# A change to a kernel

A Trainium2 kernel in raw Bass. Each change is traced through the code before it is run; then its result is given, and at the end why.

## The inputs

From the reference program:

~~~python
D_MODEL = 1024
BATCH = 1
SEQ = 256
DEPTH = 2
DEC_BATCH = 8
DEC_SEQ = 4
PAST_LEN = 2048
PAGE_SIZE = 128
D_MIX = D_MODEL
GROUP_W = D_MIX // 4
H_A = 4
HD_A = GROUP_W // H_A
CONV_W = 4
LRU_C = 8.0
H_B = 4
DK_B = GROUP_W // H_B
DV_B = GROUP_W // H_B
H_C = 4
DK_C = GROUP_W // H_C
DV_C = GROUP_W // H_C
H_D = 4
DK_D = GROUP_W // H_D
DV_D = GROUP_W // H_D
CHUNK = 64
ROPE_BASE = 10000.0
D_FF = 2816
N_EXPERTS = 8
TOP_K = 2
D_FF_EXPERT = 1408
N_DENSE = (DEPTH + 1) // 2
N_MOE = DEPTH // 2
ALPHA = (2.0 * DEPTH) ** 0.25
BETA = (8.0 * DEPTH) ** -0.25
LN_EPS = 1e-5
HEAD_EPS = 1e-6
NEG_BIG = -1e30
LB_FLOOR = 1e-30
PROJ_SIZES = (GROUP_W, GROUP_W,
              H_B * DK_B, H_B * DK_B, H_B * DV_B, H_B * DV_B, H_B, H_B,
              H_C * DK_C, H_C * DK_C, H_C * DV_C, H_C * DV_C,
              H_D * DK_D, H_D * DK_D, H_D * DV_D, H_D * DV_D)
D_IN = sum(PROJ_SIZES)
kernel_name = 'hybrid_rglru_mlstm_retnet_hgrn2_decode_step'
~~~

The reference program's inputs, by name, type and shape:

~~~text
x_prompt: float32 [1, 256, 1024]
x_sample: float32 [8, 4, 1024]
state_rglru_h: float32 [2, 8, 256]
state_rglru_conv: float32 [2, 8, 3, 256]
state_mlstm_C: float32 [2, 8, 4, 64, 64]
state_mlstm_n: float32 [2, 8, 4, 64]
state_mlstm_m: float32 [2, 8, 4]
state_ret_S: float32 [2, 8, 4, 64, 64]
state_hgrn_S: float32 [2, 8, 4, 64, 64]
w_in: float32 [2, 1024, 3592]
w_out: float32 [2, 1024, 1024]
ln_mix_g: float32 [2, 1024]
ln_mix_b: float32 [2, 1024]
ln_ffn_g: float32 [2, 1024]
ln_ffn_b: float32 [2, 1024]
conv_w: float32 [2, 4, 256]
conv_b: float32 [2, 256]
lru_wr: float32 [2, 4, 64, 64]
lru_br: float32 [2, 256]
lru_wi: float32 [2, 4, 64, 64]
lru_bi: float32 [2, 256]
lru_lambda: float32 [2, 256]
mlstm_bi: float32 [2, 4]
mlstm_bf: float32 [2, 4]
mlstm_norm_g: float32 [2, 256]
ret_norm_g: float32 [2, 256]
hgrn_lb: float32 [2, 256]
hgrn_norm_g: float32 [2, 256]
ffn_w1: float32 [1, 1024, 2816]
ffn_w3: float32 [1, 1024, 2816]
ffn_w2: float32 [1, 2816, 1024]
moe_router: float32 [1, 1024, 8]
moe_router_b: float32 [1, 8]
moe_w1: float32 [1, 8, 1024, 1408]
moe_w3: float32 [1, 8, 1024, 1408]
moe_w2: float32 [1, 8, 1408, 1024]
~~~

## The kernel

This version passes the check below. Parts that the changes do not touch are left out, as marked.

~~~python
from contextlib import ExitStack
import numpy as np
import concourse.bass as bass
from concourse import mybir
F32 = mybir.dt.float32
U32 = mybir.dt.uint32
ALU = mybir.AluOpType
ACT = mybir.ActivationFunctionType
AX_X = mybir.AxisListType.X
P = 128
D, KT = 1024, 8
SEQ, NB, DSEQ = 256, 8, 4
NS = NB * DSEQ
T = SEQ + NS
DEPTH, GW, NH, HD = 2, 256, 4, 64
PAST = 2048
D_FF, NE, D_FE = 2816, 8, 1408
# ... lines 18 to 38 left out
SEVEN_GROUPS = ((0, 2), (2, 5), (5, 7))
CAP, NG, GT = 96, 3, 32
HALVES = slice(0, P), slice(P, T)
TH = T // 2
TOKEN_HALVES = slice(0, TH), slice(TH, T)
LN_HALVES = TOKEN_HALVES, HALVES, HALVES[::-1]
ROWS_ORDER = (1, 0, 2)
NUP, KH, KD = 11, KT // 2, 11
HALF_OUT, HALF_DOWN = 6, 5
# ... lines 48 to 54 stand in the diff
W1_AT = (0, 1, 9, 10, 11, 12, 13, 14)
W3_AT = (2, 3, 4, 15, 5, 6, 7, 8)
STORES = 3 * 2 + 2
HR = P // NH
VEC = {}
for _name, _rows in (("ln_mix_g", 16), ("ln_mix_b", 16), ("ln_ffn_g", 16), ("ln_ffn_b", 16), ("conv_w", 16),
                     ("conv_b", 4), ("lru_br", 4), ("lru_bi", 4), ("lru_lambda", 4), ("mlstm_norm_g", 4),
                     ("ret_norm_g", 4), ("hgrn_norm_g", 4), ("hgrn_lb", 4)):
# ... lines 63 to 75 left out
x_sum ln_mean_ps ln_sq ln_fold ln_var_ps ln_xc ln_sd ln_xn z_xc dve_chain
y_stored lgp_ps lgp_done logits_ps first_xe xtk_ps xtk_done flag_ready lg_ready xg_zeroed small_zeroed sel_done pos_ps count_ps places_done oh_ready oh_ps
idx_ready gate_exp x_sent xgt_in_0 xgt_in_1 xe_done d_x d_x_ps u1_step u3_step u3_last ht_done dn_step
moe_s moe_h y_ev y_last y_sent gh_ready gh_ps gt_ready comb_ps base_ready sample_in z_total zs_ps glo_in_0 glo_in_1 glo_in_2 ln_room dl_step ghi_in_0 ghi_in_1 ghi_in_2 ln_rows_in z_sq z_sd y_rows gate_row d_up
# ... lines 80 to 115 left out
def shape_tables():
    parts, where, at = [], {}, 0
    def put(name, a):
        nonlocal at
# ... lines 120 to 123 left out
        where[name] = (at, a.shape[0], a.shape[1:])
        parts.append(flat)
        at += flat.shape[1]
# ... lines 127 to 130 left out
    put("slot0", np.ones((P, 1)) * (CAP * np.arange(NE))[None])
# ... lines 132 to 135 left out
    half = HD // 2
    put("room", np.zeros((P, P)))
    pos = np.concatenate([np.arange(SEQ), PAST + np.tile(np.arange(DSEQ), NB)]).astype(np.float32)
    inv = (np.float32(10000.0) ** (-np.arange(half, dtype=np.float32) / np.float32(half))).astype(np.float32)
    ang = (pos[None, :] * inv[:, None]).astype(np.float32)
    rows = r % HD % half
    put("cos", np.cos(ang.astype(np.float64))[rows])
    put("sin", np.sin(ang.astype(np.float64))[rows] * np.where(r % HD < half, -1.0, 1.0)[:, None])
# ... lines 144 to 175 left out
    put("slots", np.ones((P, 1)) * np.arange(CAP)[None])
    put("tokmean", (r[:, None] % GT == r[None] % GT) / D)
    return np.ascontiguousarray(np.concatenate(parts, 1)), where
def decoder_kernel(nc, A, out, tab, where):
    with ExitStack() as ctx:
        def sb(name, shape):
            return ctx.enter_context(nc.sbuf_tensor(name, shape, F32))
        S = {n: ctx.enter_context(nc.semaphore(n)) for n in SEMAPHORES}
# ... lines 184 to 214 left out
        w2_last = [ctx.enter_context(nc.semaphore(f"w2_last_{j}")) for j in range(NCH)]
        w2_full = [ctx.enter_context(nc.semaphore(f"w2_full_{j}")) for j in range(NCH)]
        UP = sb("up_slots", [P, 11, 2048])
        OV = sb("overlay", [P, 11264])
        TB = sb("tables", [P, tab.shape[1]])
# ... lines 220 to 222 left out
        MB = sb("mix_or_moe", [P, 8588])
# ... lines 224 to 226 left out
        SM = sb("small", [P, 600])
        LC = sb("layer_consts", [P, 16])
        PS = ctx.enter_context(nc.psum_tensor("ps", [P, 8, 512], F32))
        def tb(name):
            at, rows, shape = where[name]
            n = int(np.prod(shape))
            a = TB[0:rows, at:at + n]
            if len(shape) == 2:
                a = a.rearrange("p (a b) -> p a b", a=shape[0])
            return a
        def cut(buf, at, *shape):
            a = buf[:, at:at + int(np.prod(shape))]
            if len(shape) == 2:
                a = a.rearrange("p (a b) -> p a b", a=shape[0])
            if len(shape) == 3:
                a = a.rearrange("p (a b c) -> p a b c", a=shape[0], b=shape[1])
            if len(shape) == 4:
                a = a.rearrange("p (a b c d) -> p a b c d", a=shape[0], b=shape[1], c=shape[2])
            return a
        VE, STC, GB, M0, RW, RB = (CO_[:, at:at + n] for at, n in COLS.values())
# ... lines 247 to 249 left out
        ident = tb("ident")
        onesc = tb("ones")
# ... lines 252 to 255 left out
        SQS = [cut(OV, at * T, KT, T) for at in (0, NPT, 0)]
        XS, RSTD, SDEV = (cut(OV, at * T, 1, T)[:, 0] for at in (25, 26, 27))
# ... lines 258 to 262 left out
        VT = cut(MB, 0, 3, 6 * P + NH)
        KTK = cut(MB, 2316, 2, 3, 2 * P)
        S0 = cut(MB, 3852, 3, 2 * NB * HD)
        WT = cut(MB, 6924, NH, WS)
        VALUES_AT = ((0, HD + 1), (NH * (HD + 1), HD), (NH * (HD + 1) + 2 * P, HD))
        UPF = UP[:, :, :].rearrange("p a b -> p (a b)")
# ... lines 269 to 273 left out
        W2ALL = cut(OV, 0, FT, D)
        W2 = [W2ALL[:, i] for i in range(FT)]
        W2_PARTS = ((0, 3), (3, 6), (6, 9), (9, FT))
        XE = [cut(MB, 768 * i, KT, CAP) for i in range(2)]
        XGT = [cut(MB, 1536 + 768 * i, NG, D // NCH) for i in range(2)]
        HID = [cut(MB, 3584 + NG * CH * i, NG, CH) for i in range(2)]
        free_tb, late_tb = where["before"][0], where["gatesel"][0]
        XTK = cut(TB, free_tb + NG * CO, 3, D)
        YB = cut(TB, free_tb, NG, CO)
        HT = cut(TB, free_tb + 3 * D + NG * CO, NG, FT, GT)
        GLO, GHI = cut(OV, 0, 3, D), cut(OV, 3 * D, 3, D)
# ... lines 285 to 293 stand in the diff
        sil_d = cut(TB, free_tb + NG * CO + 3 * D, 2, T)
        YE = cut(TB, free_tb + NG * CO, KT, T)
        GROW = TB[0:NE, free_tb + NG * CO + 3 * D + 2 * T:free_tb + NG * CO + 3 * D + 3 * T]
        vec = {name: VE[:, at:at + n] for name, (at, n) in VEC.items()}
        def slot(s):
            return UP[:, s, :].rearrange("p (k n) -> p k n", k=8)
        TU = cut(OV, NPT * T, 4, KH, TH)
        UPSUM = [[cut(UPF, 8 * 2048 + 3072 * h + 1024 * i, 2, KH, P) for i in range(3)] for h in range(2)]
        UPB = [UP[:, s:s + 2, :].rearrange("p j (k n) -> p j k n", n=256) for s, _ in UP_SLOTS]
# ... lines 303 to 305 left out
        TD = [cut(MB, 0, KD, TH), cut(MB, KD * TH, KD, TH), None, cut(MB, 6924, KD, TH)]
        T3D = [cut(MB, 2 * KD * TH, 2, TH), cut(MB, 2 * KD * TH + 2 * TH, 2, TH)]
# ... lines 308 to 312 left out
        BLOCKS = [[cut(UPF, at + 512 * j, KH, P) for j in range(7)] for at in SEVEN_AT]
        SEVEN_OUT = [cut(UPF, at, n, TH) for at, n in ((6 * 2048 + 9530, 2), (3584, 3), (6 * 2048 + 9818, 2))]
# ... lines 315 to 328 left out
        rotmp = cut(MB, 6924, 2, T), cut(MB, 6924 + 576, 2, T)
# ... lines 330 to 349 left out
        CHOICE, ROW = (SM[:, at:at + 6].rearrange("p (n t) -> p n t", n=2) for at in (216, 222))
        E2, G1, G2, FIRST, GDIF, GLOW, GHIGH = (SM[:, 228 + 3 * i:231 + 3 * i] for i in range(7))
        ZSUM, ZMEAN, ZSQ, ZSD, HIGH, GEARLY, HLAST = (SM[:, 249 + 3 * i:252 + 3 * i] for i in range(7))
# ... lines 353 to 355 left out
        XG = nc.dram_tensor("expert_tokens", (NE * CAP, D), F32, kind="Internal").ap()
        YG = nc.dram_tensor("expert_rows", (NE * CAP, D), F32, kind="Internal").ap()
# ... lines 358 to 366 left out
        def values_of(kind, rows, t):
            at, step = VALUES_AT[kind]
            return VT[rows, t, at:at + NH * step].rearrange("p (h v) -> p h v", v=step)[:, :, 0:HD]
# ... lines 370 to 372 left out
        def _(sp):
            def x_half_in(i):
                k = slice(4 * i, 4 * i + 4)
# ... lines 376 to 380 left out
            def down_in(m):
                for j, s in enumerate(DOWN_SLOTS[m % 2]):
# ... lines 383 to 470 left out
            def last_down_weights():
                rows = w2[NE - 1].rearrange("(p i) d -> p i d", i=FT)
                wide = UPF[:, 9 * D_FE:9 * D_FE + 8 * D].rearrange("p (i d) -> p i d", d=D)
                pair = UPF[:, 0:2 * D].rearrange("p (i d) -> p i d", d=D)
# ... lines 475 to 480 left out
                sp.dma_start(pair, rows[:, 9:FT, :]).then_inc(w2_last[3], 16)
                sp.wait_ge(S["dn_step"], FT * (NE - 1))
                sp.dma_start(W2ALL[:, 7:8, :], rows[:, 8:9, :]).then_inc(w2_last[2], 16)
            def down_weights(e):
                rows = w2[e].rearrange("(p i) d -> p i d", i=FT)
                for j, (i, end) in enumerate(W2_PARTS):
                    sp.wait_ge(S["dn_step"], FT * (e - 1) + end)
# ... lines 488 to 491 left out
            def first_down_part(j):
                i, end = W2_PARTS[j]
                sp.dma_start(W2ALL[:, i:end, :], w2[0].rearrange("(p i) d -> p i d", i=FT)[:, i:end, :]).then_inc(w2_full[j], 16)
# ... lines 495 to 521 left out
            for c in range(NCH):
                sp.dma_start(ZLAST[GT * c:GT * c + GT, :], XTK[0:NS, 2, CO * c:CO * c + CO]).then_inc(S["sample_in"], 16)
# ... lines 524 to 529 left out
            for c in range(NCH):
                sp.dma_start(ys[:, CO * c:CO * c + CO], ZLAST[GT * c:GT * c + GT, :]).then_inc(S["y_stored"], 16)
            sp.wait_ge(S["y_stored"], 16 * (2 + NCH))
        @block.gpsimd
        def _(pool):
# ... lines 535 to 551 left out
            for l in range(DEPTH):
# ... lines 553 to 566 left out
                def values(vm, kind):
                    pool.tensor_tensor(
                        vm.rearrange("p (b v) -> p b v", b=NB), SAMPLE_VALUES[kind].unsqueeze(1).to_broadcast([P, NB, HD]),
                        tb("batchmask").unsqueeze(2).to_broadcast([P, NB, HD]), ALU.mult).then_inc(S["vm_ready"], 1)
                pool.wait_ge(*mark("ml_ac", "vt", l))
                values(VM_ML, 0)
                if l == 0:
                    for e in range(NE):
                        pool.dma_start(XG[CAP * e:CAP * e + CAP, :], tab[0:CAP, 0:D]).then_inc(S["xg_zeroed"], 16)
# ... lines 576 to 607 left out
            def expert_tokens(e):
                src = XG[CAP * e:CAP * e + CAP, :].rearrange("(g t) (q n) -> q t g n", g=NG, q=NCH)
                for q in range(NCH):
                    pool.dma_start(XGT[e % 2][GT * q:GT * q + GT], src[q]).then_inc(S[f"xgt_in_{e % 2}"], 16)
# ... lines 612 to 617 left out
            for i, name in enumerate(("ln_ffn_g", "ln_ffn_b")):
                pool.dma_start(LNROWS[:, i], A[name][1:2, :].to_broadcast([P, D])).then_inc(S["ln_rows_in"], 16)
# ... lines 620 to 633 left out
        def _(pe):
            def mm(o, lhsT, rhs, start=True, stop=True):
                return pe.matmul(o, lhsT, rhs, start=start, stop=stop)
            def tr(o, src, k):
                return pe.transpose(o, src, ident[0:k, 0:k])
# ... lines 639 to 641 left out
            def mean(q, h, evicted, count):
# ... lines 643 to 649 left out
                mm(PS[:, 6, c], tb("lnmean"), X[:, 7, c], False, True).then_inc(S["ln_mean_ps"], 1)
# ... lines 651 to 665 left out
            def mix(l):
# ... lines 667 to 681 left out
                def proj_tile(i, *cols):
                    cols = cols or (slice(0, T),)
# ... lines 684 to 694 left out
                def seven(q, start, end):
# ... lines 696 to 699 left out
                    for j in range(start, end):
                        g = 0 if j < 2 else 1 if j < 5 else 2
                        at = j - SEVEN_GROUPS[g][0]
# ... lines 703 to 843 left out
                def value(kind):
                    at, step = VALUES_AT[kind]
# ... lines 846 to 903 left out
                if l == 0:
# ... lines 905 to 909 left out
                    for h, sem in enumerate((S["first_panel_in"], full[0])):
# ... lines 911 to 1095 left out
            for l in range(DEPTH):
# ... lines 1097 to 1106 left out
                for part in ((0, 1, 6, 7, 4, 5), (2, 3)):
                    for b in range(2):
                        for n, k in enumerate(part):
                            if b == 0 and n % 2 == 0:
                                pe.wait_ge(S["mixed"], 4 * l + (n // 2 + 1 if len(part) > 2 else 4))
# ... lines 1112 to 1290 left out
            def x_rows(t, i):
                n = P if t < 2 else NS
                for k in range(4 * i, 4 * i + 4):
                    last = tr(PS[0:n, 2 + 2 * t + i, (k % 4) * P:(k % 4) * P + P], X[:, k, t * P:t * P + n], P)
# ... lines 1295 to 1299 left out
            for k in range(KT):
                if k % 4 == 0:
                    pe.wait_ge(S["ln_sq"], 4 * 2 + 2 + k // 4 + 1)
                last = mm(PS[:, 7, c], tb("lnmean"), SQS[2][:, k, c], k == 0, k == KT - 1)
# ... lines 1304 to 1320 left out
            for t in range(3):
                n = P if t < 2 else NS
                last = mm(PS[0:n, 0, t * NE:t * NE + NE], LGP[:, t * P:t * P + n], tb("groupsum"))
# ... lines 1324 to 1331 left out
            mm(PS[:, 0, 0:3 * NE], tb("before"), sel, True, False)
# ... lines 1333 to 1339 left out
            def first_tokens():
                pe.wait_ge(S["xtk_done"], 6)
                for g in range(NG):
                    for t in range(3):
# ... lines 1344 to 1346 left out
                        for q in range(NCH):
                            last = mm(PS[GT * q:GT * q + GT, 5 + g, 0:CO], OH[0:n, t, GT * g:GT * g + GT],
                                      XTK[0:n, t, CO * q:CO * q + CO], t == 0, t == 2)
                    last.then_inc(S["oh_ps"], 1)
            def up_product(e, k, w, g, bank):
                for j in range(NCH):
                    last = mm(PS[GT * j:GT * j + GT, bank, 0:CH], XE[e % 2][:, k, GT * g:GT * g + GT],
                              w[k][:, CH * j:CH * j + CH], k == 0, k == KT - 1)
                return last
            def up_step(e, k, w, sem, step, banks):
                if k % 2 == 0:
                    pe.wait_ge(sem[k // 2], 16 * (e + 1))
                for g in range(NG):
                    if e == 1 and step is S["u1_step"] and k == 0 and g == 2:
                        pe.wait_ge(S["moe_h"], 1)
# ... lines 1362 to 1374 left out
            def w2_part(e, j):
                return (w2_full[j], 16 * (e + 1)) if e < NE - 1 else (w2_last[j], 32 if j == 2 else 16)
            def down(e, first_bank):
                pe.wait_ge(S["ht_done"], NG * (e + 1))
                for i in range(FT):
                    if i % 3 == 0:
                        pe.wait_ge(*w2_part(e, i // 3))
                    for g in range(NG):
                        for c in range(NCH):
                            last = mm(PS[GT * c:GT * c + GT, first_bank + g, 0:CO], HT[:, g, i],
                                      W2[i][:, CO * c:CO * c + CO], i == 0, i == FT - 1)
                    last.then_inc(S["dn_step"], 1)
            def last_slots():
# ... lines 1388 to 1396 stand in the diff
                    for k in range(KT):
                        if g == 0 and k % 2 == 0:
                            pe.wait_ge(w3_full[k // 2], 16 * NE)
                        for j in range(NCH):
# ... lines 1401 to 1434 stand in the diff
            def sample_sums():
                for i, col in enumerate((ZSUM, ZSQ)):
                    pe.wait_ge(S["z_total"], i + 1)
                    mm(PS[:, 7, CO + i:CO + i + 1], tb("tokmean"), col[:, 2:3]).then_inc(S["zs_ps"], 1)
            with pe.If(sparse):
                pe.sem_inc(S["ln_room"], 1)
                first_up()
                for e in range(NE):
                    a, b = (0, 3) if e % 2 == 0 else (3, 0)
                    if e:
                        pe.wait_ge(S["xe_done"], e + 1)
                        if e >= 2:
                            pe.wait_ge(S["moe_h"], NG * e)
# ... lines 1448 to 1456 left out
                    for k in range(KT):
                        if k == 0 and e == 1:
                            pe.wait_ge(S["moe_h"], NG)
                        if k == 0 and e >= 2:
                            pe.wait_ge(S["y_ev"], NG * (e - 1))
                        up_step(e, k, W3, w3_full, S["u3_step"], range(b, b + NG))
                    if e:
                        pe.wait_ge(S["moe_s"], NG * (e + 1))
# ... lines 1465 to 1472 stand in the diff
                for t in range(3):
                    n = P if t < 2 else NS
                    last = tr(PS[0:NE, 0, t * P:t * P + n], GTOK[0:n, t], n)
                last.then_inc(S["d_gate_ps"], 1)
                pe.sem_inc(S["first_xe"], 1)
                pe.sem_inc(S["xe_done"], 1)
                for e in range(1, NE):
                    pe.wait_ge(S[f"xgt_in_{e % 2}"], 64 * ((e + 1) // 2))
                    pe.sem_inc(S["xe_done"], 1)
                pe.wait_ge(S["xtk_done"], 6)
                for t in range(3):
                    n = P if t < 2 else NS
                    for k in range(KT):
                        last = tr(PS[:, 1 + 2 * t + k // 4, (k % 4) * P:(k % 4) * P + n], XTK[0:n, t, k::KT], n)
                last.then_inc(S["d_x_ps"], 1)
                pe.wait_ge(S["d_x"], 1)
                for e in range(NE):
                    if e:
                        pe.wait_ge(S["moe_h"], FT * e)
                    mm(PS[:, 0, 0:T], ident[0:NE, e:e + 1].to_broadcast([NE, P]), GROW).then_inc(S["d_gate_ps"], 1)
# ... lines 1493 to 1495 left out
                    for i in range(FT):
                        if i >= 2:
                            pe.wait_ge(S["moe_h"], FT * e + i - 1)
                        for half, w in enumerate((W1, W3)):
                            for k in range(KT):
                                last = mm(PS[:, 1 + 2 * (i % 2) + half, 0:T], w[k][:, i::FT], X[:, k],
                                          k == 0, k == KT - 1)
                        last.then_inc(S["d_up"], 1)
                    pe.wait_ge(S["d_up"], FT * e + FT)
                    pe.sem_inc(S["u1_step"], KT)
                    pe.sem_inc(S["u3_step"], KT)
                    pe.wait_ge(S["moe_h"], FT * e + FT)
                    for j in range(NCH):
                        pe.wait_ge(*w2_part(e, j))
                    w2 = W2LAST if e == NE - 1 else W2
                    for m in range(KT):
                        if m >= 2 or e:
                            pe.wait_ge(S["d_ye"], 1 + KT * e + max(m - 1, 0))
                        for i in range(FT):
                            last = mm(PS[:, 5 + m % 2, 0:T], w2[i][:, m * P:m * P + P], hid_d[:, i], i == 0, i == FT - 1)
                        last.then_inc(S["d_dn"], 1)
                    pe.wait_ge(S["d_dn"], KT * e + KT)
                    pe.sem_inc(S["dn_step"], FT)
                pe.wait_ge(S["d_ye"], 1 + KT * NE)
                for t in range(3):
                    n = P if t < 2 else NS
                    for k in range(KT):
                        last = tr(PS[0:n, 2 * t + k // 4, (k % 4) * P:(k % 4) * P + P], YE[:, k, t * P:t * P + n], P)
# ... lines 1524 to 1527 left out
        def _(act):
            def f(o, i, fn, **kw):
                return act.activation(o, i, fn, **kw)
# ... lines 1531 to 1554 left out
            def mix(l):
# ... lines 1556 to 1559 left out
                def tile(i):
                    n = ORDER[i // 2] + i % 2
                    act.wait_ge(S["in_ps"], N_IN * l + dense(i) + 1)
                    f(proj[:, n], PS[:, 3 if l and i == 2 else i % 2, 0:T], ACT.Copy).then_inc(S["in_ev"], 1)
                def seven(q, g):
# ... lines 1565 to 1568 left out
                    f(SEVEN_OUT[g], PS[:, (3 * q + g) % 2, 0:n * TH].rearrange("p (n t) -> p n t", n=n), ACT.Copy
# ... lines 1570 to 1583 left out
                def values(bank, kind, name):
                    need(name.replace("_ac", "_ps"), "vt")
                    at, step = VALUES_AT[kind]
                    dst = VT[:, 0:2, at:at + NH * step].rearrange("p t (h v) -> p t h v", v=step)[:, :, :, 0:HD]
                    f(dst, PS[:, bank, :].rearrange("p (t h v) -> p t h v", t=2, h=NH), ACT.Copy)
                    f(values_of(kind, slice(0, NS), 2), PS[0:NS, bank + 1, 0:256].rearrange("p (h v) -> p h v", h=NH), ACT.Copy)
                    end(f(SAMPLE_VALUES[kind], PS[:, bank + 1, 256:256 + HD], ACT.Copy), name, "vt")
# ... lines 1591 to 1707 left out
            def up_s1(n):
# ... lines 1709 to 1711 left out
                ffn_done(f(S1B[n % 2], PS[:, 2 * (n % 2):2 * (n % 2) + 2, 0:TH], ACT.Copy), "ffn_ac", "s1", n)
            def x_rows(t):
                n = P if t < 2 else NS
                for i in range(2):
                    act.wait_ge(S["xtk_ps"], 2 * ROWS_ORDER.index(t) + i + 1)
                    f(XTK[0:n, t, 512 * i:512 * i + 512], PS[0:n, 2 + 2 * t + i, :], ACT.Copy
                      ).then_inc(S["xtk_done"], 1)
            for l in range(DEPTH):
# ... lines 1720 to 1737 left out
                if l == 0:
                    def up_s5(n):
# ... lines 1740 to 1742 left out
                        ffn_done(f(S5B, PS[:, 6:8, 0:TH], ACT.Copy), "ffn_ac", "s5", n)
# ... lines 1744 to 1778 left out
            def last_norm():
                for t in range(2):
                    act.wait_ge(S["z_xc"], t + 1)
                    f(GHI[:, t], XTK[:, t], ACT.Square, bias=ZMEAN[:, t:t + 1], accum_out=ZSQ[:, t:t + 1]).then_inc(S["z_sq"], 1)
                    act.wait_ge(S["z_sq"], t + 1)
                    f(ZSD[:, t:t + 1], ZSQ[:, t:t + 1], ACT.Sqrt, scale=1.0 / D, bias=LN_EPS).then_inc(S["z_sd"], 1)
                act.wait_ge(S["z_xc"], 3)
                f(GHI[:, 2, 0:CO], ZLAST, ACT.Square, bias=ZMEAN[:, 2:3], accum_out=ZSQ[:, 2:3]).then_inc(S["z_total"], 1)
                act.wait_ge(S["zs_ps"], 2)
                f(ZSD[:, 2:3], PS[:, 7, CO + 1:CO + 2], ACT.Sqrt, bias=LN_EPS).then_inc(S["z_sd"], 1)
            with act.If(sparse):
# ... lines 1790 to 1793 left out
                def rows_out(e):
                    act.wait_ge(S["dn_step"], FT * (e + 1))
                    if e:
                        act.wait_ge(S["y_sent"], 64 * e)
                    for g in range(NG):
                        f(YB[:, g], PS[:, (0 if e == NE - 2 else 3 * ((e + 1) % 2)) + g, 0:CO], ACT.Copy).then_inc(S["y_ev"], 1)
                    act.wait_ge(S["y_ev"], NG * (e + 1))
                    dst = YG[CAP * e:CAP * e + CAP, :].rearrange("(g t) (c n) -> c t g n", g=NG, c=NCH)
                    for c in range(NCH):
                        act.dma_start(dst[c], YB[GT * c:GT * c + GT, :, :]).then_inc(S["y_sent"], 16)
                silu(0)
                for e in range(1, NE):
# ... lines 1806 to 1814 stand in the diff
                    for i in range(FT):
                        act.wait_ge(S["d_up"], FT * e + i + 1)
                        if e or i >= 2:
                            act.wait_ge(S["moe_h"], FT * e + max(i - 1, 0))
                        f(sil_d[:, i % 2], PS[:, 1 + 2 * (i % 2), 0:T], ACT.Silu).then_inc(S["moe_s"], 1)
                act.wait_ge(S["d_ye"], 1 + KT * NE)
                act.sem_inc(S["y_sent"], 64 * (NE - 1))
                last_norm()
        @block.vector
        def _(v):
            chain = [0]
            def link(ins):
                chain[0] += 1
                ins.then_inc(S["dve_chain"], 1)
                v.wait_ge(S["dve_chain"], chain[0])
# ... lines 1830 to 1832 left out
            tt, ts, stt, cp = v.tensor_tensor, v.tensor_scalar, v.scalar_tensor_tensor, v.tensor_copy
# ... lines 1834 to 1840 left out
            link(stt(t0, lam, -1.0, lam, M, MX))
# ... lines 1842 to 1867 left out
            def decay_const():
                link(tt(pl, pl, z, M))
                link(ts(t0, lam, -1.0, 0.0, M, MX))
                link(stt(t0, pl, 2.0, t0, M, AD))
# ... lines 1872 to 1875 left out
            def residual(m, c, bank, evicted):
                x2 = X[:, 2 * m:2 * m + 2, c]
                stt(x2, x2, ALPHA, PS[:, bank:bank + 2, c], M, AD).then_inc(evicted, 1)
# ... lines 1879 to 1889 left out
            def center(q, h):
# ... lines 1891 to 1893 left out
                for i in range(2):
                    x4 = X[:, 4 * i:4 * i + 4, c]
                    tt(x4, x4, PS[:, 6, c].unsqueeze(1).to_broadcast([P, 4, n]), SU).then_inc(S["ln_xc"], 1)
# ... lines 1897 to 1906 left out
            def scale_tiles(q, l, h, g, tiles):
                c = LN_HALVES[q][h]
                for k in tiles:
                    stt(X[:, k, c], X[:, k, c], vec[g][:, KT * l + k:KT * l + k + 1], RSTD[:, c], M, M
# ... lines 1911 to 1914 left out
            def mix(l):
# ... lines 1916 to 1924 left out
                def gate_bias():
# ... lines 1926 to 1928 left out
                    end(stt(rtmp, rlf, -1.0, rlf, M, MX), "gate_dv", "abs")
                def gate_rows():
                    need("gate_ac", "ln")
                    link(stt(rlf, rlf, 0.0, rtmp, MN, SU))
                    v.tensor_tensor_scan(rb, tb("keep256"), rlf, 0.0, M, AD)
                    link(cp(rtmp, rlf))
                    link(v.memset(rtmp[:, SEQ:T:DSEQ], NEG))
                    link(tt(N0S[:, 48:56], rlf[:, SEQ:T:DSEQ], M0[:, l, :], AD))
                    link(cp(rlf, rli))
                def gate_maxima():
                    link(tt(rlf[:, SEQ:T:DSEQ], rli[:, SEQ:T:DSEQ], N0S[:, 48:56], MX))
                    link(v.tensor_tensor_scan(rm, rtmp, rlf, 0.0, AD, MX))
                    cp(M1[:, 0:1], rm[:, SEQ - 1:SEQ])
                    cp(M1[:, 1:1 + NB], rm[:, SEQ + DSEQ - 1:T:DSEQ])
                    tt(rli, rli, rb, SU)
                    link(tt(rb, rb, rm, SU))
                    m0b = M0[:, l, :].unsqueeze(2).to_broadcast([P, NB, DSEQ])
                    tt(risc.rearrange(four, b=NB), rb[:, SEQ:T].rearrange(four, b=NB), m0b, AD)
                    ts(rtmp[:, 0:SEQ], rli[:, 0:SEQ], rb[:, SEQ - 1:SEQ], None, AD)
                    aend = rb[:, SEQ + DSEQ - 1:T:DSEQ].unsqueeze(2).to_broadcast([P, NB, DSEQ])
                    end(tt(rtmp[:, SEQ:T].rearrange(four, b=NB), rli[:, SEQ:T].rearrange(four, b=NB), aend, AD),
                        "gate_dv", "rows")
                def gate_cols():
                    need("gate_ps", "mcol")
                    cp(mcol[:, 0:2], PS[:, 6, 0:16].rearrange("p (t k h) -> p t k h", t=2, k=2))
                    cp(mcol[0:NS, 2, 0], PS[0:NS, 6, 16:20])
                    end_wait(cp(mcol[:, 2, 1, 0:1], PS[:, 6, 20:21]), "gate_dv", "mcol")
# ... lines 1956 to 2301 left out
                end_wait(cp(SC0[:, :, :], PS[:, 4, 0:P].rearrange("p (a v) -> p a v", a=2)), "hg_dv", "c0")
# ... lines 2303 to 2390 left out
            def hidden_sums(g):
                k, n = 2 * g, min(2, KD - 2 * g)
                pair = hid[:, 2 * k:2 * k + 2 * n].rearrange("p (a b) t -> p a b t", b=2)
# ... lines 2394 to 2402 left out
            for l in range(DEPTH):
# ... lines 2404 to 2431 left out
                else:
# ... lines 2433 to 2442 left out
                    cp(LGP[:, first], PS[:, 0, 0:first.stop - first.start]).then_inc(S["lgp_done"], 1)
                if l == 0:
# ... lines 2445 to 2497 left out
                    def down_panel(m, a, b, c):
# ... lines 2499 to 2512 left out
                        stt(top[:, 0:TH], top[:, 0:TH], ALPHA, PS[:, a, 0:TH], M, AD)
# ... lines 2514 to 2549 left out
            cp(LGP[:, second], PS[:, 1, 0:second.stop - second.start]).then_inc(S["lgp_done"], 1)
            v.wait_ge(S["logits_ps"], 1)
            tt(LG[:, 0:2], PS[:, 0, 0:2 * NE].rearrange("p (t e) -> p t e", t=2), RB[:, :].unsqueeze(1).to_broadcast([P, 2, NE]), AD)
# ... lines 2553 to 2559 left out
            iota = tb("iota8").unsqueeze(1).unsqueeze(1).to_broadcast([P, 2, 3, NE])
            link(cp(CHOICE, TOPI[:, :, 0:2].rearrange("p t n -> p n t")))
            link(tt(EQ, iota, CHOICE.unsqueeze(3).to_broadcast([P, 2, 3, NE]), ALU.is_equal))
# ... lines 2563 to 2565 left out
            slot0 = tb("slot0").unsqueeze(1).to_broadcast([P, 3, NE])
            stt(PB[:, 0:2], PS[:, 0, 0:16].rearrange("p (t e) -> p t e", t=2), CAP - 1.0, slot0[:, 0:2], MN, AD)
            stt(PB[0:NS, 2], PS[0:NS, 0, 16:24], CAP - 1.0, slot0[0:NS, 2], MN, AD).then_inc(S["places_done"], 1)
            v.wait_ge(S["places_done"], 1)
            for t in range(3):
                ts(OH[:, t], tb("slots"), PB[:, t, 0:1], SEL[:, t, 0:1], ALU.is_equal, M).then_inc(S["oh_ready"], 1)
            v.wait_ge(S["count_ps"], 1)
            link(v.tensor_reduce(ZSUM[0:1, 0:1], PS[0:1, 1, 0:NE], AX_X, MX))
            ts(FLAG[:, :], ZSUM[0:1, 0:1], float(CAP), None, ALU.is_le).then_inc(S["flag_ready"], 1)
            link(tt(PICK, EQ, PB.unsqueeze(1).to_broadcast([P, 2, 3, NE]), M))
# ... lines 2576 to 2578 left out
            def gate_values():
# ... lines 2580 to 2587 left out
                link(tt(GHIGH, G1, GDIF, SU))
                link(tt(HIGH, ROW[:, 0], ROW[:, 1], MX))
                ts(SLOT[:, 2], HIGH, CAP * (NE - 1) - 1.0, None, MN).then_inc(S["idx_ready"], 1)
                ts(HLAST, HIGH, CAP * (NE - 1.0), None, SU)
                link(ts(GEARLY, HIGH, CAP * (NE - 1) - 0.5, None, ALU.is_lt))
                link(tt(GEARLY, GEARLY, GHIGH, M))
            v.wait_ge(S["flag_ready"], 1)
            sparse = v.value_load(FLAG[0:1, 0:1], min_val=0, max_val=1)
            def last_norm():
                v.wait_ge(S["ln_rows_in"], 32 * (1 + NCH))
                for t in range(2):
                    v.wait_ge(S["z_sq"], t + 1)
                    link(stt(XTK[:, t], XTK[:, t], ZMEAN[:, t:t + 1], LNROWS[:, 0], AD, M))
                    if t == 0:
                        v.wait_ge(S["zs_ps"], 1)
                        sig(ts(ZMEAN[:, 2:3], PS[:, 7, CO:CO + 1], -1.0, None, M), S["z_xc"], 3)
                for t in range(2):
                    v.wait_ge(S["z_sd"], t + 1)
                    link(v.reciprocal(ZSD[:, t:t + 1], ZSD[:, t:t + 1]))
                    stt(XTK[:, t], XTK[:, t], ZSD[:, t:t + 1], LNROWS[:, 1], M, AD).then_inc(S["y_rows"], 1)
                v.wait_ge(S["z_total"], 2)
                link(stt(ZLAST, ZLAST, ZMEAN[:, 2:3], LNLAST[:, 0], AD, M))
                v.wait_ge(S["z_sd"], 3)
                link(v.reciprocal(ZSD[:, 2:3], ZSD[:, 2:3]))
                stt(ZLAST, ZLAST, ZSD[:, 2:3], LNLAST[:, 1], M, AD).then_inc(S["y_rows"], 1)
            before = chain[0]
            with v.If(sparse):
                def tokens(e):
# ... lines 2616 to 2618 left out
                    for g in range(NG):
                        last = v.transpose(XE[e % 2][:, :, GT * g:GT * g + GT],
                                           XGT[e % 2][:, g].rearrange("p (n k) -> p k n", k=KT))
                    last.then_inc(S["xe_done"], 1)
                def cols(e, g):
                    if e and g == 0:
                        v.wait_ge(S["dn_step"], FT * e)
                    v.wait_ge(S["moe_h"], NG * e + g + 1)
                    v.transpose(HT[:, g], HID[e % 2][:, g].rearrange("p (q i) -> p i q", i=FT)).then_inc(S["ht_done"], 1)
                def hidden(e):
                    if e < NE - 1:
                        v.wait_ge(S["u3_step"], KT * (e + 1))
                    for g in range(NG):
# ... lines 2632 to 2635 left out
                        tt(h, h, PS[:, (3 if e == NE - 1 else 3 * ((e + 1) % 2)) + g, 0:CH], M).then_inc(S["moe_h"], 1)
                        if e == NE - 1:
                            cols(e, g)
                for g in range(NG):
                    v.wait_ge(S["oh_ps"], g + 1)
                    v.transpose(XE[0][:, :, GT * g:GT * g + GT], PS[:, 5 + g, 0:CO].rearrange("p (n k) -> p k n", k=KT)
                                ).then_inc(S["first_xe" if g < 2 else "xe_done"], 1)
                gate_values()
                v.wait_ge(S["x_sent"], 96)
                link(ts(XTK, XTK, ALPHA, None, M))
                for e in range(NE):
                    if e:
                        for g in range(NG):
                            cols(e - 1, g)
# ... lines 2650 to 2668 stand in the diff
                    v.wait_ge(S[f"glo_in_{t}"], 16)
                    link(stt(XTK[0:n, t], GLO[0:n, t], GLOW[0:n, t:t + 1], XTK[0:n, t], M, AD))
                    v.wait_ge(S[f"ghi_in_{t}"], 16)
                    last = stt(XTK[0:n, t], GHI[0:n, t], GEARLY[0:n, t:t + 1], XTK[0:n, t], M, AD)
                    if t == 2:
                        last.then_inc(S["base_ready"], 1)
                link(last)
# ... lines 2676 to 2684 stand in the diff
                chain[0] = before
                gate_values()
                link(tt(GTOK, EQ[:, 0], G1.unsqueeze(2).to_broadcast([P, 3, NE]), M))
                link(tt(SEL, EQ[:, 1], G2.unsqueeze(2).to_broadcast([P, 3, NE]), M))
                tt(GTOK, GTOK, SEL, AD).then_inc(S["gate_row"], 1)
                v.wait_ge(S["d_gate_ps"], 1)
                v.wait_ge(S["x_sent"], 96)
                link(cp(GROW, PS[0:NE, 0, 0:T]))
# ... lines 2693 to 2695 left out
                for t in range(3):
                    n = P if t < 2 else NS
                    for i in range(2):
                        last = cp(X[:, 4 * i:4 * i + 4, t * P:t * P + n],
                                  PS[:, 1 + 2 * t + i, :].rearrange("p (k t) -> p k t", k=4)[:, :, 0:n])
                last.then_inc(S["d_x"], 1)
                for e in range(NE):
                    v.wait_ge(S["d_gate_ps"], e + 2)
                    for i in range(FT):
                        v.wait_ge(S["moe_s"], FT * e + i + 1)
                        h = sil_d[:, i % 2]
                        link(tt(h, h, PS[:, 2 + 2 * (i % 2), 0:T], M))
                        tt(hid_d[:, i], h, PS[:, 0, 0:T], M).then_inc(S["moe_h"], 1)
# ... lines 2709 to 2713 left out
                for t in range(3):
# ... lines 2715 to 2717 left out
                    for i in range(2):
                        last = cp(XTK[0:n, t, 512 * i:512 * i + 512], PS[0:n, 2 * t + i, :])
                    link(last)
                v.sem_inc(S["base_ready"], 1)
                for t in range(2):
                    link(v.tensor_reduce(ZSUM[:, t:t + 1], XTK[:, t], AX_X, AD))
                    sig(ts(ZMEAN[:, t:t + 1], ZSUM[:, t:t + 1], -1.0 / D, None, M), S["z_xc"], t + 1)
                v.wait_ge(S["sample_in"], 16 * NCH)
                v.tensor_reduce(ZSUM[:, 2:3], ZLAST, AX_X, AD).then_inc(S["z_total"], 1)
# ... lines 2727 to 2729 left out
def _panels(w, starts, width=256):
    l, d, _ = w.shape
    out = np.empty((l, len(starts), P, d // P * width), np.float32)
    for i, c in enumerate(starts):
        out[:, i] = w[:, :, c:c + width].reshape(l, d // P, P, width).transpose(0, 2, 1, 3).reshape(l, P, -1)
    return out
def _exchanged(w, axis, tiles):
    w = np.moveaxis(w.copy(), axis, 0)
    for at in tiles:
        w[at:at + P] = np.concatenate([w[at + HD:at + P], w[at:at + HD]], 0)
    return np.moveaxis(w, 0, axis)
def _arrays(a):
# ... lines 2742 to 2758 left out
    order = [blocks[:, :, :, half, :, out] for out, half in ((0, 0), (0, 1), (1, 1), (1, 0))]
# ... lines 2760 to 2768 left out
    for ri, n in enumerate(("lru_wr", "lru_wi")):
# ... lines 2770 to 2781 left out
def _results(r):
    c = r["columns"].transpose(0, 2, 1)
    def rows(at, shape):
        n = int(np.prod(shape[1:])) // P
        return np.ascontiguousarray(c[:, at:at + n].reshape(shape))
# ... lines 2787 to 2790 left out
    both = []
# ... lines 2792 to 2812 left out
~~~

## The check

Each version is built for the chip and then run in the instruction-level simulator with its race detector on. The run must end, and the outputs must be finite and agree with the reference within bounds. A version can fail by a data race, a semaphore race, a deadlock, NaN or inf, wrong values, a read of memory that it has not written, or a refusal by the build. The simulator fills memory that was never written with NaN and refuses most reads of bytes that still belong to an earlier tile.

## Change 1, to the kernel above

~~~diff
--- before.py
+++ after.py
@@ -48,7 +48,6 @@
 NCH = 4
 CH, CO = D_FE // NCH, D // NCH
 FT = D_FE // P
-SLOT_AT = (((6, 0), (7, 0), (6, T)), ((6, P), (7, P), (7, T)), ((6, SEQ), (7, SEQ), (6, T + P)))
 UP_SLOTS = [((0, 1), (6, 7), (2, 3))[n % 3] if n < 8 else ((0, 1), (6, 7))[n % 2] for n in range(NUP)]
 DOWN_SLOTS = ((2, 3, 4), (8, 9, 10))
 U1_BANKS = [(0, 1, 2), (6, 7, 3)] + [(0, 1, 2) if e % 2 == 0 else (3, 4, 5) for e in range(2, NE)]
@@ -285,9 +284,9 @@
         LNROWS, LNLAST = cut(MB, 5696, 2, D), cut(MB, 5696 + 2 * D, 2, CO)
         ZLAST = OV[:, 8 * D + 2 * CO:8 * D + 3 * CO]
         W2LAST = [UPF[:, 9 * D_FE + D * i:9 * D_FE + D * i + D] for i in range(8)] + [W2[7], UPF[:, 0:D], UPF[:, D:2 * D]]
-        GH = cut(MB, 2 * KT * CAP, 3, NG, NCH * GT)
-        GTR = [MB[:, at:at + T] for at in (0, T, 8288)]
-        YLAST = cut(MB, 2688, NG, CO)
+        GH = cut(MB, 2 * KT * CAP, 3, 2, NCH * GT)
+        GTR = [MB[:, at:at + T] for at in (0, T)]
+        YLAST = [MB[:, 2688:2688 + 2 * CO], MB[:, 2688 + 2 * CO:2688 + 3 * CO]]
         LGP = MB[:, 8000:8000 + T]
         OH = cut(MB, 8000 + T, 3, CAP)
         hid_d = cut(MB, 3584, FT, T)
@@ -1388,9 +1387,8 @@
                 pe.wait_ge(S["gh_ready"], 1)
                 for t in range(3):
                     n = P if t < 2 else NS
-                    for g in range(NG):
-                        bank, at = SLOT_AT[t][g]
-                        last = tr(PS[:, bank, at:at + n], GH[0:n, t, g], n)
+                    for part in range(2):
+                        last = tr(PS[:, 6 + part, t * P:t * P + n], GH[0:n, t, part], n)
                 last.then_inc(S["gh_ps"], 1)
             def last_up():
                 for g in range(NG):
@@ -1401,34 +1399,56 @@
                             last = mm(PS[GT * j:GT * j + GT, 3 + g, 0:CH], XE[1][:, k, GT * g:GT * g + GT],
                                       W3[k][:, CH * j:CH * j + CH], k == 0, k == KT - 1)
                     last.then_inc(S["u3_last"], 1)
-            def last_rows(g):
-                if g == 0:
-                    pe.wait_ge(S["gt_ready"], 1)
-                    pe.wait_ge(S["moe_h"], NG * NE)
-                pe.wait_ge(S["y_last"], g + 1)
-                groups = [slice(GT * c, GT * c + GT) for c in range(NCH)]
-                for c, r in enumerate(groups):
-                    mm(PS[:, 4 + c, 0:CO], GTR[g][r, 0:P], YLAST[r, g], g == 0, g == NG - 1 and c > 0)
-                for c, r in enumerate(groups):
-                    last = mm(PS[r, 4, CO:2 * CO], GTR[g][r, SEQ:T], YLAST[r, g], False, g == NG - 1)
-                if g == NG - 1:
-                    last.then_inc(S["comb_ps"], 1)
-                    for i in range(NG):
-                        for c, r in enumerate(groups):
-                            last = mm(PS[:, c, 0:CO], GTR[i][r, P:SEQ], YLAST[r, i], i == 0, i == NG - 1)
-                    last.then_inc(S["comb_ps"], 1)
+            def pair_down(i):
+                if i % 3 == 0:
+                    pe.wait_ge(*w2_part(NE - 1, i // 3))
+                for half in range(2):
+                    for g in range(2):
+                        q = GT * (2 * half + g)
+                        last = mm(PS[q:q + GT, 0, 0:2 * CO], HT[:, g, i], W2LAST[i][:, 2 * CO * half:2 * CO * half + 2 * CO],
+                                  i == 0, i == FT - 1)
+                return last
+            def third_down(i):
+                for c in range(NCH):
+                    last = mm(PS[GT * c:GT * c + GT, 1, 0:CO], HT[:, 2, i], W2LAST[i][:, CO * c:CO * c + CO],
+                              i == 0, i == FT - 1)
+                return last
+            def pair_rows(out, cols):
+                for j in range(2):
+                    for half in range(2):
+                        r = slice(2 * GT * half, 2 * GT * half + 2 * GT)
+                        mm(out(2 * half + j), GTR[0][r, cols], YLAST[0][r, CO * j:CO * j + CO], True, False)
+            def third_rows(out, cols):
+                for c in range(NCH):
+                    r = slice(GT * c, GT * c + GT)
+                    last = mm(out(c), GTR[1][r, cols], YLAST[1][r], False, True)
+                last.then_inc(S["comb_ps"], 1)
+            def first_tile(c):
+                return PS[:, 4 + c, 0:CO]
+            def second_tile(c):
+                return PS[:, c, CO:2 * CO]
+            def sample_tile(c):
+                return PS[GT * c:GT * c + GT, 4, CO:2 * CO]
             def last_down():
-                for g in range(NG):
-                    if g == 2:
-                        last_rows(0)
-                    pe.wait_ge(S["ht_done"], NG * (NE - 1) + g + 1)
-                    for i in range(FT):
-                        if i % 3 == 0 and g == 0:
-                            pe.wait_ge(*w2_part(NE - 1, i // 3))
-                        for c in range(NCH):
-                            last = mm(PS[GT * c:GT * c + GT, g, 0:CO], HT[:, g, i],
-                                      W2LAST[i][:, CO * c:CO * c + CO], i == 0, i == FT - 1)
-                    last.then_inc(S["dl_step"], 1)
+                pe.wait_ge(S["ht_done"], NG * (NE - 1) + 2)
+                for i in range(FT):
+                    last = pair_down(i)
+                last.then_inc(S["dl_step"], 1)
+                pe.wait_ge(S["ht_done"], NG * NE)
+                for i in range(FT):
+                    last = third_down(i)
+                last.then_inc(S["dl_step"], 1)
+                pe.wait_ge(S["gt_ready"], 1)
+                pe.wait_ge(S["moe_h"], NG * NE)
+                pe.wait_ge(S["y_last"], 1)
+                pair_rows(first_tile, slice(0, P))
+                pe.wait_ge(S["y_last"], 2)
+                third_rows(first_tile, slice(0, P))
+                pair_rows(second_tile, slice(P, SEQ))
+                third_rows(second_tile, slice(P, SEQ))
+                pe.wait_ge(S["z_xc"], 1)
+                pair_rows(sample_tile, slice(SEQ, T))
+                third_rows(sample_tile, slice(SEQ, T))
             first_tokens()
             pe.wait_ge(S["flag_ready"], 1)
             sparse = pe.value_load(FLAG[0:1, 0:1], min_val=0, max_val=1)
@@ -1465,8 +1485,6 @@
                         down(e - 1, a)
                 pe.wait_ge(S["y_ev"], NG * (NE - 1))
                 last_down()
-                last_rows(1)
-                last_rows(2)
                 sample_sums()
             with pe.Else():
                 pe.wait_ge(S["gate_row"], 1)
@@ -1806,9 +1824,9 @@
                     silu(e)
                     rows_out(e - 1)
                 sqrt_ready()
-                for g in range(NG):
-                    act.wait_ge(S["dl_step"], g + 1)
-                    f(YLAST[:, g], PS[:, g, 0:CO], ACT.Copy).then_inc(S["y_last"], 1)
+                for part in range(2):
+                    act.wait_ge(S["dl_step"], part + 1)
+                    f(YLAST[part], PS[:, part, 0:(2 - part) * CO], ACT.Copy).then_inc(S["y_last"], 1)
                 last_norm()
             with act.Else():
                 for e in range(NE):
@@ -2650,19 +2668,17 @@
                     if e + 1 < NE:
                         tokens(e + 1)
                     else:
-                        slots = tb("slots").rearrange("p (g s) -> p g s", g=NG).unsqueeze(2).to_broadcast([P, NG, NCH, GT])
+                        pair = tb("slots")[:, 0:2 * GT].unsqueeze(1).to_broadcast([P, 2, 2 * GT])
+                        third = tb("slots")[:, 2 * GT:CAP].unsqueeze(1).to_broadcast([P, NCH, GT])
                         for t in range(3):
-                            last = ts(GH[:, t].rearrange("p g (c s) -> p g c s", c=NCH), slots, HLAST[:, t:t + 1],
+                            ts(GH[:, t, 0].rearrange("p (c s) -> p c s", c=2), pair, HLAST[:, t:t + 1],
+                               GHIGH[:, t:t + 1], ALU.is_equal, M)
+                            last = ts(GH[:, t, 1].rearrange("p (c s) -> p c s", c=NCH), third, HLAST[:, t:t + 1],
                                       GHIGH[:, t:t + 1], ALU.is_equal, M)
                         last.then_inc(S["gh_ready"], 1)
                         v.wait_ge(S["gh_ps"], 1)
                         cp(GTR[0], PS[:, 6, 0:T])
-                        cp(GTR[1], PS[:, 7, 0:T])
-                        for t in range(3):
-                            bank, at = SLOT_AT[t][2]
-                            n = P if t < 2 else NS
-                            last = cp(GTR[2][:, t * P:t * P + n], PS[:, bank, at:at + n])
-                        last.then_inc(S["gt_ready"], 1)
+                        cp(GTR[1], PS[:, 7, 0:T]).then_inc(S["gt_ready"], 1)
                     hidden(e)
                 for t in (2, 0, 1):
                     n = P if t < 2 else NS
@@ -2676,9 +2692,10 @@
                 for t, bank in ((0, 4), (1, 0)):
                     z = XTK[:, t].rearrange("p (b n) -> p b n", n=CO)
                     v.wait_ge(S["comb_ps"], t + 1)
-                    link(stt(z, PS[:, bank:bank + 4, 0:CO], 1.0, z, M, AD, accum_out=ZSUM[:, t:t + 1]))
+                    link(stt(z, PS[:, bank:bank + 4, CO * t:CO * t + CO], 1.0, z, M, AD, accum_out=ZSUM[:, t:t + 1]))
                     sig(ts(ZMEAN[:, t:t + 1], ZSUM[:, t:t + 1], -1.0 / D, None, M), S["z_xc"], t + 1)
                 v.wait_ge(S["sample_in"], 16 * NCH)
+                v.wait_ge(S["comb_ps"], 3)
                 stt(ZLAST, PS[:, 4, CO:2 * CO], 1.0, ZLAST, M, AD, accum_out=ZSUM[:, 2:3]).then_inc(S["z_total"], 1)
                 last_norm()
             with v.Else():
~~~

### Trace

1. The hunks, in order.
- `SLOT_AT` removed.
- `GH` shrinks to 3×2×128, `GTR` to two rows, `YLAST` becomes two pieces, of 512 and 256 columns, in MB.
- `last_slots`: transposes go to banks 6 and 7 at `t * P`.
- `last_rows` is replaced by `pair_down` (bank 0), `third_down` (bank 1), `pair_rows`, `third_rows` (banks 4–7, 0–3, 4); `comb_ps` now counts 3; waits on `ht_done`, `gt_ready`, `moe_h`, `y_last`, `z_xc`.
- `last_rows(1)` and `last_rows(2)` calls removed.
- ScalarE copies banks 0 and 1 into `YLAST[part]`; `y_last` counts 2.
- VectorE builds `GH` from `pair` and `third`, copies two `GTR` rows.
- VectorE reads columns `CO * t`, and waits `comb_ps` 3 before `ZLAST`.

2. Constants and space. CO = 256, GT = 32, CAP = 96, FT = 11, T = 288. `GH` is MB 1536..2304, `GTR` 0..576, `YLAST[0]` 2688..3200, `YLAST[1]` 3200..3456. Every range lies inside its old one. The copy widths `(2 - part) * CO` are 512 and 256 and match the two pieces. The transposes in `last_slots` reach column 288 of banks 6 and 7, and `cp(GTR[..], PS[:, 6 or 7, 0:T])` reads exactly the columns 0..128, 128..256, 256..288 they write.

3. Does the layout agree? `pair_down`: q = 32·(2·half+g), so partition 64·half + s holds slot s (0..63) with output columns 512·half..512·half+512. `GH[:, t, 0]` is (c=2, s=64) over slots 0..63, so `GTR[0]` row 64c+s is the gate for slot s. `pair_rows` with r = 64·half..64·half+64 reads `YLAST[0][r, CO*j:...]`, model columns 512·half + 256·j, into `out(2*half + j)`, which is chunk 2·half+j. `third_down` puts slot 64+s, chunk c, on partition 32c+s; `GH[:, t, 1]` repeats slots 64..95 four times; `third_rows` contracts rows 32c..32c+32 into `out(c)`. The arithmetic matches.

4. Written-bits. The Trainium skill, PSUM — Partial Sum Buffer, states that a first matmul clears the bits over its bank and the quadrants it writes, and leaves data alone. `pair_down` has four groups in bank 0, one per quadrant, each with `i == 0`. `first_tile` and `second_tile` have one group per bank, started in `pair_rows`, ended in `third_rows`. `second_tile(0)` overwrites bank 0 columns 256..512 after `y_last` ≥ 2, so both copies are complete. `sample_tile(c)` starts in bank 4, quadrant c, one group per quadrant; the first tile's data in columns 0..256 stays. No group clears another open group.

5. Counts. `dl_step`: two increments, waits 1 and 2. `y_last`: two increments, waits 1 and 2. `comb_ps`: three `third_rows` calls, waits 1, 2, 3. `ht_done` waits 23 and 24 come from `cols(7, g)`. `z_xc` 1 is signalled after the t = 0 read, which needs only `comb_ps` 1, given before the PE wait. No cycle appears. ScalarE's `last_norm` first needs `z_xc` 1 and 2, both ahead of the `comb_ps` 3 wait; `z_xc` 3 comes after it. The `Else` branch's handling of these semaphores is unchanged.

6. Bank conflicts between engines.
- ScalarE reads bank 0 (part 0) while the PE runs `third_down` in bank 1: different banks.
- ScalarE reads bank 1 while `pair_rows(first_tile)` writes banks 4–7; bank 4 and 5 readers in `hidden(7)` are closed by `pe.wait_ge(S["moe_h"], NG * NE)`, banks 6 and 7 by `gt_ready`.
- `second_tile` writes banks 0–3 while VectorE reads 4–7; bank 3's reader is covered by `moe_h` 24, bank 2's by `y_ev` 21.
- `sample_tile` writes bank 4 only after `pe.wait_ge(S["z_xc"], 1)`, which follows the linked read of banks 4–7; VectorE then reads banks 0–3.
- `sample_sums` writes bank 7 after `z_total`.
Each pair has its wait.

7. Do two row tiles write one bank? The same page states that different row tiles may not access one bank at the same time, that the ISA cannot prevent it and software must synchronise them; column tiles may share a bank. The Trainium skill, TensorE: Matmul & The Clock Gate, states that the row of the tile comes from the operands' start partition and that matmuls in distinct row groups run concurrently, starting about 4 ns apart. The new sequences, as (rows → bank):
- `pair_rows(first_tile)`: 0–63→4, 64–127→6, 0–63→5, 64–127→7. Then `y_last` 2, which does not wait on these matmuls. `third_rows`: 0–31→4, 32–63→5, 64–95→6, 96–127→7. Each bank is written from overlapping row groups: bank 4 by rows 0–63 then 0–31, bank 5 by 0–63 then 32–63, bank 6 by 64–127 then 64–95, bank 7 by 64–127 then 96–127. Matmuls with disjoint rows go to different banks.
- `second_tile`: the same pattern on banks 0–3, whose earlier PE writes finished before `y_last` 2.
- `sample_tile`: `pair_rows` gives 0–63→bank 4 quadrant 0, 64–127→bank 4 quadrant 2, 0–63→quadrant 1, 64–127→quadrant 3; `third_rows` gives four row tiles into bank 4, quadrants 0..3. These are different row tiles in one bank with no wait between them.

8. Is that last sequence a collision? The measured collision between row tiles is for one bank × quadrant. In `sample_tile` each quadrant is written only from overlapping rows: quadrant 0 by 0–63 and 0–31, quadrant 1 by 0–63 and 32–63, quadrant 2 by 64–127 and 64–95, quadrant 3 by 64–127 and 96–127. Disjoint row tiles always meet different quadrants, and different quadrants of one bank are stated to be accessible together. The line that separates them is `PS[GT * c:GT * c + GT, 4, CO:2 * CO]`. The first tile's bank 4 writes completed before `comb_ps` 1, hence before `z_xc` 1. Whether a 64-row tile followed by a nested 32-row tile can overlap in time, the Trainium skill does not say; both need the same array cells for their weights, and matmuls complete in program order.

9. Removed waits. The old block held `gt_ready`, `moe_h` 24, `y_last` and `w2_part`; all return in `last_down`, with `w2_part` at i = 0, 3, 6, 9 in `pair_down`, before `third_down` reads the same weights. `YLAST` writes follow `dl_step`; its readers wait `y_last` 1 for part 0 and 2 for part 1.

10. VectorE neighbours. The paired `ts` writes into `GH` are disjoint; `gh_ready` sits on the last in the FIFO queue. The two `cp` into `GTR` are disjoint, and `gt_ready` sits on the second. `ZLAST` reads bank 4 after `comb_ps` 3. Operands stay legal: N ≤ 512, start partitions 0/32/64/96, one PSUM input per instruction.

11. Weighing. Layout, bits, counts and cross-engine bank use all close on printed lines. The riskiest new access is the bank 4 write of `sample_tile` after VectorE's read of banks 4–7, closed by `pe.wait_ge(S["z_xc"], 1)`. The remaining doubt is the unwaited 64-row then 32-row accumulation into one bank, which would show as a PSUM conflict. The forecast is a pass.

Verdict before the run: it passes the check (chance of passing: 70 in 100).

### Result

The version passed the check. It also gave the right result on a Trainium2 chip.

## Why change 1 passed

A near version failed with a data race:

~~~text
PsumBankConflict: PSUM bank conflict (core 0): DVE READ(ps) and the earlier PE WRITE(ps) both use PSUM bank 4, partitions 0-31, and nothing orders them: the earlier instruction is PE instruction #5377 and engine DVE is only synchronized with PE instructions through #5368.
Prior Instruction I-6889 :  PE Matmult out=[dt.float32@ps_set+2304:[[4096, 32], [1, 256]]] in=[dt.float32@mix_or_moe_set+3200:[[8588, 32], [1, 256]], dt.float32@mix_or_moe_set+544:[[8588, 32], [1, 32]]] start_tensor_calc=False stop_tensor_calc=True tile_size=(32, 32) tile_position=(0, 0) 
[cut]
~~~

From that version to this one:

~~~diff
--- before.py
+++ after.py
@@ -1414,9 +1414,9 @@
                               i == 0, i == FT - 1)
                 return last
-            def pair_rows(out, cols, start):
+            def pair_rows(out, cols):
                 for j in range(2):
                     for half in range(2):
                         r = slice(2 * GT * half, 2 * GT * half + 2 * GT)
-                        mm(out(2 * half + j), GTR[0][r, cols], YLAST[0][r, CO * j:CO * j + CO], start, False)
+                        mm(out(2 * half + j), GTR[0][r, cols], YLAST[0][r, CO * j:CO * j + CO], True, False)
             def third_rows(out, cols):
                 for c in range(NCH):
@@ -1436,18 +1436,17 @@
                 last.then_inc(S["dl_step"], 1)
                 pe.wait_ge(S["ht_done"], NG * NE)
-                for i in range(0, 6):
-                    third_down(i)
+                for i in range(FT):
+                    last = third_down(i)
+                last.then_inc(S["dl_step"], 1)
                 pe.wait_ge(S["gt_ready"], 1)
                 pe.wait_ge(S["moe_h"], NG * NE)
                 pe.wait_ge(S["y_last"], 1)
-                pair_rows(first_tile, slice(0, P), True)
-                for i in range(6, FT):
-                    last = third_down(i)
-                last.then_inc(S["dl_step"], 1)
-                pair_rows(sample_tile, slice(SEQ, T), False)
+                pair_rows(first_tile, slice(0, P))
                 pe.wait_ge(S["y_last"], 2)
                 third_rows(first_tile, slice(0, P))
-                pair_rows(second_tile, slice(P, SEQ), True)
+                pair_rows(second_tile, slice(P, SEQ))
                 third_rows(second_tile, slice(P, SEQ))
+                pe.wait_ge(S["z_xc"], 1)
+                pair_rows(sample_tile, slice(SEQ, T))
                 third_rows(sample_tile, slice(SEQ, T))
             first_tokens()
~~~

The weakest place is PSUM bank 4. `first_tile(0)` fills columns 0..256, VectorE reads banks 4–7 after `comb_ps` 1, and `sample_tile` writes columns 256..512 of that bank. The Trainium skill, PSUM — Partial Sum Buffer, states that two engines in one bank × quadrant collide even at disjoint columns, so the columns give no protection. The line that does is `pe.wait_ge(S["z_xc"], 1)`: VectorE signals `z_xc` 1 only after the linked `stt` over `PS[:, bank:bank + 4, ...]` completes.

The near version lacked that wait: `third_rows(sample_tile, ...)` followed the second tile directly. The message names I-6889, a 32×32 matmul into bank 4, partitions 0-31. Its offset 2304 is 4·512 + 256; its inputs 3200 and 544 are `YLAST[1]` and `GTR[1]` at column 256 (288 + 256). That is `third_rows(sample_tile)` with c = 0. The message cuts off before it prints the VectorE reader, but its counts fix it. The write is PE instruction #5377 and VectorE is synchronized through #5368. The eight instructions between them are the four `pair_rows` and four `third_rows` matmuls of the second tile, so #5368 is the matmul that raises `comb_ps` 1. The reader is the t = 0 `stt`, which waits only for `comb_ps` 1.

The move has a second effect. `pair_rows(sample_tile, ...)` now starts its groups with `True`, which clears bank 4's written-bits; this is harmless because the first tile's group has ended by then. The later `ZLAST` read of bank 4 is held by `v.wait_ge(S["comb_ps"], 3)`. The chip run gave the right result; the near version on a chip: not run.

The trace in hindsight. Step 8 claims more than its source gives. Step 6 decided it, pairing the `sample_tile` write to bank 4 with `pe.wait_ge(S["z_xc"], 1)`, the wait the near version lacked; step 11 named the same line.

Step 5 rested on left-out lines for VectorE's wait before the last `hidden` product. Step 8 rested on a guess about a 64-row tile followed by a nested 32-row tile in one bank. It also applied the statement that different quadrants of one bank are accessible together to row tiles. The PSUM page states that for two engines and for column tiles; for different row tiles it forbids the same bank with no exception for quadrants, and it measures only the case of one bank × quadrant. The checker raised no conflict there and the chip run gave right values, which settles that doubt for this version only, not as a general rule.

To carry over. When matmul groups are repacked so that two outputs share a PSUM bank and quadrant in different columns, check that each later PE write into that bank and quadrant waits on a semaphore raised after the other engine's read of it completes, or that the read waits for that write.
